# Softmax normalisation and probability transposes in the attention heads, plus filler matmuls around the residual gaps to keep TensorE clocked up

A Trainium2 kernel in raw Bass, reviewed for correctness before it was run.

## The reference

~~~python
import jax, jax.numpy as jnp
from jax import lax
import numpy as np
D_MODEL = 2048
BATCH = 1
SEQ = 256
DEPTH = 2
GRID_W = 64
CTX_LEN = 256
N_MIXERS = 2
MIXER_MLA = 0
MIXER_FOURIER = 1
N_MLA_LAYERS = (DEPTH + 1) // 2
N_FNO_LAYERS = DEPTH // 2
N_HEADS = 16
Q_LORA = 512
KV_LORA = 512
QK_NOPE = 128
QK_ROPE = 64
V_DIM = 128
ROPE_BASE = 10000.0
Q_BLOCK = 128
SM_SCALE = (QK_NOPE + QK_ROPE) ** -0.5
FNO_GROUPS = 8
FNO_GROUP_DIM = D_MODEL // FNO_GROUPS
D_FF = 5632
CONV_W = 3
NORM_EPS = 1e-6
N_MOD = 6
kernel_name = "hybrid_mla_fnet_convffn_dit"
def _rmsnorm(x, g):
    xf = x.astype(jnp.float32)
    y = xf * lax.rsqrt(jnp.mean(xf * xf, axis=-1, keepdims=True) + NORM_EPS)
    return (y * g.astype(jnp.float32)).astype(x.dtype)
def _ada(cond, w, b):
    m = jax.nn.silu(cond) @ w + b
    m = m.reshape(m.shape[:-1] + (N_MOD, D_MODEL))
    return jnp.split(m, N_MOD, axis=-2)
def _modulate(h, shift, scale):
    return h * (1 + scale) + shift
def _axial_rope_tables(n, dtype):
    rows = n // GRID_W
    r, col = jnp.meshgrid(jnp.arange(rows, dtype=jnp.float32),
                          jnp.arange(GRID_W, dtype=jnp.float32), indexing="ij")
    r = r.reshape(-1)
    col = col.reshape(-1)
    half = QK_ROPE // 2
    inv_freq = jnp.power(ROPE_BASE, -jnp.arange(0, half, 2, dtype=jnp.float32) / half)
    ang_r = r[:, None] * inv_freq
    ang_c = col[:, None] * inv_freq
    ang = jnp.concatenate([ang_r, ang_r, ang_c, ang_c], axis=-1)
    return jnp.cos(ang).astype(dtype), jnp.sin(ang).astype(dtype)
def _rotate_axial(u):
    half = QK_ROPE // 2
    q = half // 2
    a1, a2 = u[..., :q], u[..., q:half]
    b1, b2 = u[..., half:half + q], u[..., half + q:]
    return jnp.concatenate([-a2, a1, -b2, b1], axis=-1)
def _apply_rope(u, cos, sin):
    return u * cos + _rotate_axial(u) * sin
def _mla_down(h, w_dqkv):
    d = h @ w_dqkv
    return d[..., :Q_LORA], d[..., Q_LORA:Q_LORA + KV_LORA], d[..., Q_LORA + KV_LORA:]
def _mla_queries(c_q, g_q, w_uq):
    b, n, _ = c_q.shape
    q = (_rmsnorm(c_q, g_q) @ w_uq).reshape(b, n, N_HEADS, QK_NOPE + QK_ROPE)
    return q[..., :QK_NOPE], q[..., QK_NOPE:]
def _mla_keys(c_kv, g_kv, w_ukv):
    b, n, _ = c_kv.shape
    kv = (_rmsnorm(c_kv, g_kv) @ w_ukv).reshape(b, n, N_HEADS, QK_NOPE + V_DIM)
    return kv[..., :QK_NOPE], kv[..., QK_NOPE:]
def _attend(qn, qr, kn, kr, v):
    s = jnp.einsum("bqhd,bkhd->bhqk", qn, kn) + jnp.einsum("bqhr,bkr->bhqk", qr, kr)
    p = jax.nn.softmax(s.astype(jnp.float32) * SM_SCALE, axis=-1).astype(v.dtype)
    return jnp.einsum("bhqk,bkhd->bqhd", p, v)
def _mla(hx, hc, w_dqkv, g_q, g_kv, w_uq, w_ukv, w_o, cos, sin, ctx_out):
    b, n, _ = hx.shape
    cq_x, ckv_x, kr_x = _mla_down(hx, w_dqkv)
    qn_x, qr_x = _mla_queries(cq_x, g_q, w_uq)
    qr_x = _apply_rope(qr_x, cos[None, :, None, :], sin[None, :, None, :])
    kn_x, v_x = _mla_keys(ckv_x, g_kv, w_ukv)
    kr_x = _apply_rope(kr_x, cos[None], sin[None])
    cq_c, ckv_c, kr_c = _mla_down(hc, w_dqkv)
    kn_c, v_c = _mla_keys(ckv_c, g_kv, w_ukv)
    kn = jnp.concatenate([kn_c, kn_x], axis=1)
    kr = jnp.concatenate([kr_c, kr_x], axis=1)
    v = jnp.concatenate([v_c, v_x], axis=1)
    nb = n // Q_BLOCK
    def to_blocks(t):
        return jnp.moveaxis(t.reshape((b, nb, Q_BLOCK) + t.shape[2:]), 1, 0)
    def block(qs):
        qn_b, qr_b = qs
        return _attend(qn_b, qr_b, kn, kr, v)
    o = lax.map(block, (to_blocks(qn_x), to_blocks(qr_x)))
    o = jnp.moveaxis(o, 0, 1).reshape(b, n, N_HEADS * V_DIM)
    yx = o @ w_o
    yc = None
    if ctx_out:
        qn_c, qr_c = _mla_queries(cq_c, g_q, w_uq)
        oc = _attend(qn_c, qr_c, kn_c, kr_c, v_c)
        yc = oc.reshape(b, hc.shape[1], N_HEADS * V_DIM) @ w_o
    return yx, yc
def _fourier_mix(h, w):
    b, n, _ = h.shape
    hg = h.astype(jnp.float32).reshape(b, n, FNO_GROUPS, FNO_GROUP_DIM)
    f = jnp.fft.fft2(hg, axes=(1, 3), norm="ortho").real
    return f.reshape(b, n, D_MODEL).astype(h.dtype) @ w
def _dwconv3(u, w, bias):
    up = jnp.pad(u, ((0, 0), (1, 1), (0, 0)))
    return up[:, :-2] * w[0] + up[:, 1:-1] * w[1] + up[:, 2:] * w[2] + bias
def _conv_ffn(h, w_up, conv_w, conv_b, w_down):
    u = _dwconv3(h @ w_up, conv_w, conv_b)
    val, gate = jnp.split(u, 2, axis=-1)
    return (val * jax.nn.silu(gate)) @ w_down
def setup_inputs(seed: int = 0) -> dict:
    key = jax.random.key(seed)
    ks = jax.random.split(key, 20)
    nrm = jax.random.normal
    f32 = jnp.float32
    D = D_MODEL
    return {
        "x": nrm(ks[0], (BATCH, SEQ, D), f32),
        "c": nrm(ks[1], (BATCH, D), f32),
        "ctx": nrm(ks[2], (BATCH, CTX_LEN, D), f32),
        "c_ctx": nrm(ks[3], (D,), f32),
        "ada_w": nrm(ks[4], (DEPTH, D, N_MOD * D), f32) * D ** -0.5,
        "ada_b": nrm(ks[5], (DEPTH, N_MOD * D), f32) * 0.02,
        "norm1_g": 1.0 + 0.02 * nrm(ks[6], (DEPTH, D), f32),
        "norm2_g": 1.0 + 0.02 * nrm(ks[7], (DEPTH, D), f32),
        "mla_w_dqkv": nrm(ks[8], (N_MLA_LAYERS, D, Q_LORA + KV_LORA + QK_ROPE), f32) * D ** -0.5,
        "mla_q_norm_g": 1.0 + 0.02 * nrm(ks[9], (N_MLA_LAYERS, Q_LORA), f32),
        "mla_kv_norm_g": 1.0 + 0.02 * nrm(ks[10], (N_MLA_LAYERS, KV_LORA), f32),
        "mla_w_uq": nrm(ks[11], (N_MLA_LAYERS, Q_LORA, N_HEADS * (QK_NOPE + QK_ROPE)), f32) * Q_LORA ** -0.5,
        "mla_w_ukv": nrm(ks[12], (N_MLA_LAYERS, KV_LORA, N_HEADS * (QK_NOPE + V_DIM)), f32) * KV_LORA ** -0.5,
        "mla_w_o": nrm(ks[13], (N_MLA_LAYERS, N_HEADS * V_DIM, D), f32) * (N_HEADS * V_DIM) ** -0.5,
        "fno_w": nrm(ks[14], (N_FNO_LAYERS, D, D), f32) * D ** -0.5,
        "ffn_w_up": nrm(ks[15], (DEPTH, D, 2 * D_FF), f32) * D ** -0.5,
        "ffn_conv_w": nrm(ks[16], (DEPTH, CONV_W, 2 * D_FF), f32) * CONV_W ** -0.5,
        "ffn_conv_b": nrm(ks[17], (DEPTH, 2 * D_FF), f32) * 0.02,
        "ffn_w_down": nrm(ks[18], (DEPTH, D_FF, D), f32) * D_FF ** -0.5,
        "final_norm_g": 1.0 + 0.02 * nrm(ks[19], (D,), f32),
    }
def reference(x, c, ctx, c_ctx, ada_w, ada_b, norm1_g, norm2_g, mla_w_dqkv, mla_q_norm_g,
              mla_kv_norm_g, mla_w_uq, mla_w_ukv, mla_w_o, fno_w, ffn_w_up, ffn_conv_w,
              ffn_conv_b, ffn_w_down, final_norm_g):
    n = x.shape[1]
    cos, sin = _axial_rope_tables(n, x.dtype)
    for i in range(DEPTH):
        kind = i % N_MIXERS
        j = i // N_MIXERS
        ctx_later = any(l % N_MIXERS == MIXER_MLA for l in range(i + 1, DEPTH))
        sh1, sc1, g1, sh2, sc2, g2 = _ada(c, ada_w[i], ada_b[i])
        hx = _modulate(_rmsnorm(x, norm1_g[i]), sh1, sc1)
        hc = None
        if kind == MIXER_MLA or ctx_later:
            csh1, csc1, cg1, csh2, csc2, cg2 = _ada(c_ctx, ada_w[i], ada_b[i])
            hc = _modulate(_rmsnorm(ctx, norm1_g[i]), csh1, csc1)
        if kind == MIXER_MLA:
            yx, yc = _mla(hx, hc, mla_w_dqkv[j], mla_q_norm_g[j], mla_kv_norm_g[j], mla_w_uq[j],
                          mla_w_ukv[j], mla_w_o[j], cos, sin, ctx_later)
        else:
            yx = _fourier_mix(hx, fno_w[j])
            yc = _fourier_mix(hc, fno_w[j]) if ctx_later else None
        x = x + g1 * yx
        x = x + g2 * _conv_ffn(_modulate(_rmsnorm(x, norm2_g[i]), sh2, sc2),
                               ffn_w_up[i], ffn_conv_w[i], ffn_conv_b[i], ffn_w_down[i])
        if ctx_later:
            ctx = ctx + cg1 * yc
            ctx = ctx + cg2 * _conv_ffn(_modulate(_rmsnorm(ctx, norm2_g[i]), csh2, csc2),
                                        ffn_w_up[i], ffn_conv_w[i], ffn_conv_b[i], ffn_w_down[i])
    return _rmsnorm(x, final_norm_g)
_drawn_inputs = setup_inputs
def setup_inputs(seed=0):
    import zlib
    import numpy as np
    out = dict(_drawn_inputs(seed))
    spreads = {}
    factors = {'norm1_g': 6.941,
     'norm2_g': 2.841,
     'mla_q_norm_g': 8.0,
     'mla_kv_norm_g': 8.0,
     'ffn_conv_b': 3.589,
     'final_norm_g': 2.922}
    for name, (base, spread) in spreads.items():
        noise = np.random.default_rng([zlib.crc32(name.encode()), seed]).standard_normal(out[name].shape)
        drawn = base * np.exp(spread * noise) if base else spread * noise
        out[name] = __import__('jax').numpy.asarray(drawn.astype(out[name].dtype))
    for name, factor in factors.items():
        out[name] = (out[name] * factor).astype(out[name].dtype)
    return out
~~~

## The kernel before

This version passed the check below.

Parts that the change does not touch are left out, as marked.

~~~python
from contextlib import ExitStack
import numpy as np
import concourse.bass as bass
from concourse import mybir
P = 128
D = 2048
KT = D // P
SEQ = 256
NTOK = 2 * SEQ
HEADS = 16
LORA = 512
LT = LORA // P
ROPE = 64
VD = 128
SM_SCALE = (128 + ROPE) ** -0.5
EPS = 1e-6
D_FF = 5632
FT = D_FF // P
PARTS = (32, 12)
UNIT = P
CH = 8 * UNIT
RING = 4
EARLY_RING = 2 * RING
ARING = 2
GRID_W = 64
FREQS = SEQ // 2 + 1
AB = 2 * FREQS + 6
TABLE_C = 2 * FREQS + 6
TABLE_S, TABLE_MS = TABLE_C + SEQ, TABLE_C + 2 * SEQ
DFT = TABLE_C + 3 * SEQ + 8
QUARTERS = 4
QK = KT // QUARTERS
MODS_EARLY = 2 * QUARTERS
N_EARLY = QUARTERS * KT
C_KR = 4 * QUARTERS
C_HEAD = C_KR + 2
N_HEAD = 2 * HEADS
C_WO = C_HEAD + N_HEAD
C_FFN0 = C_WO + 2 * KT
N_FFN = FT * 4 + FT * KT // 8
C_FNO = C_FFN0 + N_FFN
C_FFN1 = C_FNO + 2 * KT
N_CHUNKS = C_FFN1 + N_FFN
SH1, SC1, G1, SH2, SC2, G2 = range(6)
ADA_BLOCKS = [(G1, 1), (SC2, 1), (SH2, 1), (G2, 2), (6 + SC1, 2), (6 + SH2, 1), (6 + SC2, 1), (6 + G2, 1)]
B_DQKV, B_HEADS, B_WO, B_UP0, B_DOWN0, B_PART0, B_FNO, B_UP1 = range(8)
ADA_AT = [0]
for _first, _n in ADA_BLOCKS:
    ADA_AT.append(ADA_AT[-1] + KT * _n)
N_ADA = ADA_AT[-1]
def backbone(nc, xT, ctxT, cond, ada_late, ada_b, gains, lat_gains, early_w, weights, conv, consts, rope,
             dft, outT):
    f32, f32r = mybir.dt.float32, mybir.dt.float32r
    ALU, ACT, AX = mybir.AluOpType, mybir.ActivationFunctionType, mybir.AxisListType
    es = ExitStack()
    with es:
        base = -(-nc.sbuf_base // 64) * 64
        room = nc.sbuf_usable_end - base
        es.enter_context(nc.sbuf_tensor("arena", [P, (room - 64) // 4], f32))
        cursor = [0]
        def at(name, shape, dtype, offset):
            return nc.alloc_sbuf_tensor_at(name, shape, dtype, offset=base + offset)
        def place(name, shape, dtype=f32):
            offset = cursor[0]
            cursor[0] += -(-4 * int(np.prod(shape[1:])) // 32) * 32
            assert cursor[0] <= room - 64, (name, cursor[0], room)
            return at(name, shape, dtype, offset)
        x = place("x", [P, KT, SEQ])
        h_hi = place("h_hi", [P, KT, SEQ], f32r)
        h_at = cursor[0]
        h_lo = place("h_lo", [P, KT, SEQ], f32r)
        h_pre = at("h_pre", [P, KT, SEQ], f32, h_at)
        cursor[0] += 64
        raw = place("raw", [P, RING, CH])
# ... lines 75 to 84 left out
        sqt = place("sqt", [P, 2, SEQ])
        cq_sq = at("cq_sq", [P, LT, SEQ], f32, rs_at + 4 * NTOK)
        conv_at = cursor[0]
        conv_s = place("conv_s", [P, 2 * FT, 4])
        const_s = place("const_s", [P, 2, P])
        mod = place("mod", [P, 12, KT])
        mod_c = place("mod_c", [P, 2, KT])
        bias_s = place("bias_s", [P, 12, KT])
        gain_s = place("gain_s", [P, 5, KT])
        lgain_s = place("lgain_s", [P, 2, LT])
        scl = place("scl", [P, 5, KT])
        cond_s = place("cond_s", [P, KT, 2])
        silu_c = place("silu_c", [P, KT, 2])
        negmax = place("negmax", [P, 2])
        psum_row = place("psum_row", [P, 2])
        rinv = place("rinv", [P, 2])
        warm = place("warm", [P, 1])
        ada_row = place("ada_row", [P, 2, 512])
        eps = place("eps", [P, 1])
        ident, ones = const_s[:, 0, :], const_s[:, 1, :]
        phase_at = cursor[0] = -(-cursor[0] // 1024) * 1024
        ckv_hi = place("ckv_hi", [P, LT, NTOK], f32r)
        o = cursor[0]
        ckv_lo = place("ckv_lo", [P, LT, NTOK], f32r)
        ckv = at("ckv", [P, LT, NTOK], f32, o)
        cq_hi = place("cq_hi", [P, LT, SEQ], f32r)
        o = cursor[0]
        cq_lo = place("cq_lo", [P, LT, SEQ], f32r)
        cq = at("cq", [P, LT, SEQ], f32, o)
        kr_hi = place("kr_hi", [P, 2, NTOK], f32r)
        kr_mix = place("kr_mix", [P, 2, NTOK], f32r)
        heads_at = cursor[0]
        qn_hi = place("qn_hi", [P, 2, SEQ], f32r)
        qn_lo = place("qn_lo", [P, 2, SEQ], f32r)
        kn_hi = place("kn_hi", [P, 2, NTOK], f32r)
        kn_lo = place("kn_lo", [P, 2, NTOK], f32r)
        v_hi = place("v_hi", [P, 2, 4, 2 * VD], f32r)
        v_lo = place("v_lo", [P, 2, 4, 2 * VD], f32r)
        qr_hi = place("qr_hi", [P, 2, SEQ], f32r)
        qr_mix = place("qr_mix", [P, 2, 2, SEQ], f32r)
        pt_at = cursor[0]
        pt_hi = place("pt_hi", [P, 4, SEQ], f32r)
        pt_lo = place("pt_lo", [P, 4, SEQ], f32r)
        rope_s = place("rope_s", [P, 2 * SEQ + P + 4])
        cos, sin, rot = rope_s[:, 0:SEQ], rope_s[:, SEQ:2 * SEQ], rope_s[:, 2 * SEQ:2 * SEQ + P]
        pairing = rope_s[:, 2 * SEQ + P:]
        early_rows = at("early_rows", [P, 2, 512], f32, phase_at)
        early = [at("early0", [P, RING, CH], f32, ada_at), at("early1", [P, RING, CH], f32, phase_at + 4096)]
        silu_z = at("silu_z", [P, KT, 32], f32, sqt_at)
        hc_hi = at("hc_hi", [P, KT, SEQ], f32r, heads_at)
        ctx_sq = at("ctx_sq", [P, KT, SEQ], f32, heads_at)
        hc_lo = at("hc_lo", [P, KT, SEQ], f32r, heads_at + 4 * KT * SEQ)
        ctx_s = at("ctx_s", [P, KT, SEQ], f32, heads_at + 4 * KT * SEQ)
        kro = at("kro", [P, NTOK], f32, pt_at + 2048)
        krt = at("krt", [P, SEQ], f32, pt_at + 4096)
        assert heads_at + 8 * KT * SEQ <= pt_at + 2048
        prob = at("prob", [P, 2, NTOK], f32, rs_at)
        qraw = at("qraw", [P, SEQ], f32, sqt_at)
        tq = at("tq", [P, SEQ], f32, sqt_at + 4 * SEQ)
        diag = at("diag", [P, 2, P], f32, conv_at)
        cursor[0] = phase_at
        a_hi = place("a_hi", [P, PARTS[0], SEQ], f32r)
        a_lo = place("a_lo", [P, PARTS[0], SEQ], f32r)
        cv = place("cv", [P, 2, 2, SEQ])
        ga = at("ga", [P, SEQ], f32, rs_at + 12 * SEQ)
        acc1 = place("acc1", [P, D])
        cursor[0] = phase_at
        cursor[0] += 64
        ab_hi = place("ab_hi", [P, 2, 2, AB], f32r)
        ab_lo = place("ab_lo", [P, 2, 2, AB], f32r)
        assert cursor[0] <= phase_at + 4 * PARTS[1] * SEQ
        cursor[0] = phase_at + 4 * PARTS[1] * SEQ
        dft_hi = place("dft_hi", [P, 2, DFT], f32r)
        o = cursor[0]
        dft_lo = place("dft_lo", [P, 2, DFT], f32r)
        dft_s = at("dft_s", [P, 2, DFT], f32, o)
        assert cursor[0] <= phase_at + 4 * PARTS[0] * SEQ
        cursor[0] = phase_at + 4 * PARTS[0] * SEQ
        f_hi = place("f_hi", [P, KT, SEQ], f32r)
        f_lo = place("f_lo", [P, KT, SEQ], f32r)
        bank = [es.enter_context(nc.psum_tensor(f"bank{i}", [P, 512], f32)) for i in range(8)]
        sem = lambda name: es.enter_context(nc.semaphore(name))
        raw_in = [sem(f"raw_in{s}") for s in range(RING)]
        ada_in = [sem(f"ada_in{s}") for s in range(ARING)]
        early_in = [sem(f"early_in{s}") for s in range(EARLY_RING)]
        x_in, ctx_in = [[sem(f"{n}_in{r}") for r in range(4)] for n in ("x", "ctx")]
        cond_in, const_in, small_in, conv_in, dft_in = (
            sem(n) for n in ("cond_in", "const_in", "small_in", "conv_in", "dft_in"))
        stored = sem("stored")
        hi_done, lo_done, chunk_used = sem("hi_done"), sem("lo_done"), sem("chunk_used")
        silu_c_done, silu_zero, silu_ready, ada_used, early_used = (
            sem("silu_c_done"), sem("silu_zero"), sem("silu_ready"), sem("ada_used"), sem("early_used"))
        rows_out, rows_turned = sem("rows_out"), sem("rows_turned")
        ada_rows, ada_turned = sem("ada_rows"), sem("ada_turned")
        acc_cleared, ada_summed, mod_done, scl_done = (
            sem("acc_cleared"), sem("ada_summed"), sem("mod_done"), sem("scl_done"))
        sq_done, sqt_done, norm_summed, var_done, std_done, rstd_done = (
            sem(n) for n in ("sq_done", "sqt_done", "norm_summed", "var_done", "std_done", "rstd_done"))
        sq0_done, lat_sq, lat_done, xr_done = sem("sq0_done"), sem("lat_sq"), sem("lat_done"), sem("xr_done")
        eps_set = sem("eps_set")
        pre_done, h_hi_done, h_ready = sem("pre_done"), sem("h_hi_done"), sem("h_ready")
        lat_pre, lat_hi, lat_ready = sem("lat_pre"), sem("lat_hi"), sem("lat_ready")
        kr_taken, kr_rot, kr_step, kr_hi_done, kr_ready, kr_zero = (
            sem("kr_taken"), sem("kr_rot"), sem("kr_step"), sem("kr_hi_done"), sem("kr_ready"), sem("kr_zero"))
        tile_done, tile_taken, y_done, y_free = sem("tile_done"), sem("tile_taken"), sem("y_done"), sem("y_free")
        v_done, v_hi_done, v_taken, kn_done, kn_hi_done, kn_taken, q0_done, qn_hi_done, qn_taken = (
            sem(n) for n in ("v_done", "v_hi_done", "v_taken", "kn_done", "kn_hi_done", "kn_taken", "q0_done", "qn_hi_done",
                             "qn_taken"))
        rq_taken, cos_done, rot_done, sin_done, rope_done, qr_hi_done, qr_moved, qr_ready = (
            sem(n) for n in ("rq_taken", "cos_done", "rot_done", "sin_done", "rope_done", "qr_hi_done",
                             "qr_moved", "qr_ready"))
        s_done, negmax_done, exp_done, rinv_done, diag_done = (
            sem(n) for n in ("s_done", "negmax_done", "exp_done", "rinv_done", "diag_done"))
        t_done, pt_hi_done, pt_ready, o_done, o_hi_done, o_taken = (
            sem(n) for n in ("t_done", "pt_hi_done", "pt_ready", "o_done", "o_hi_done", "o_taken"))
        wide_done, mid_done, left_done, silu_done, gated, a_hi_done, a_ready = (
            sem(n) for n in ("wide_done", "mid_done", "left_done", "silu_done", "gated", "a_hi_done", "a_ready"))
        dft_hi_done, dft_ready, ab_done, ab_hi_done, ab_ready, f_hi_done = (
            sem(n) for n in ("dft_hi_done", "dft_ready", "ab_done", "ab_hi_done", "ab_ready", "f_hi_done"))
        T_UP0, T_DFT = 4, 4 + 2 * FT
        T_UP1 = T_DFT + KT
        Y_WO, Y_FFN0 = 0, KT
        Y_FNO, Y_FFN1 = Y_FFN0 + 2 * KT, Y_FFN0 + 3 * KT
        NRM_KV, NRM_Q, NRM_L0F, NRM_L1, NRM_L1F, NRM_OUT = 2, 3, 4, 5, 6, 7
        H_L0F, H_L1, H_L1F, H_OUT = 32, 48, 64, 80
        SQ_ADDS = KT - 2
        FOURIER_AT = (5, 9, 13)
        WIDE_HI, WIDE_LO = (1, 3, 6, 9, 11, 13), (2, 5, 8, 11, 13, 16)
        PART_ADA = (0, 1, 4, 5)
        SPREAD = ((1, 5), (6, 10), (11, 16))
        MOD_G2 = (MODS_EARLY + 4, MODS_EARLY + 8)
        def one(ap):
            return ap.rearrange("p o n -> p (o n)")
# ... lines 218 to 233 left out
        B_K, B_Q, B_V, B_R = 0, 1, (2, 0), 2
        ROWS_BANK = [7] * len(ADA_BLOCKS)
# ... lines 236 to 238 left out
        def _(sp):
# ... lines 240 to 255 left out
            sp.dma_start(cond_s[:, :, :], cond).then_inc(cond_in, 16)
            sp.dma_start(const_s[:, :, :], consts).then_inc(const_in, 16)
            for r in range(4):
                ks = slice(QK * r, QK * r + QK)
# ... lines 260 to 310 left out
            def ffn(c0, layer):
# ... lines 312 to 321 left out
                if layer == 0:
                    for late, (first, last) in enumerate(SPREAD):
                        with sp.Fori(first, last) as i:
                            up(c0 + 8 * i, ADA_AT[b] + 2 * (i - 1) + late, late % 2)
                        if late < 2:
                            up(c0 + 8 * last, ADA_AT[b] + 2 * (last - 1) + late, late, extra=True)
                else:
                    with sp.Fori(1, 8) as i:
# ... lines 330 to 359 left out
            ffn(C_FFN0, 0)
            sp.wait_ge(tile_taken, T_DFT)
            sp.dma_start(conv_s[:, :, :], conv[1]).then_inc(conv_in, 16)
            square(C_FNO, B_FNO)
# ... lines 364 to 390 left out
        def _(act):
# ... lines 392 to 480 left out
                    .then_inc(v_hi_done, 1)
            def keys_high(m):
                act.wait_ge(*((kn_done, m) if m else (chunk_used, kq_chunk(0) + 1)))
                act.copy(kn_hi[:, m % 2, :], bank[B_K][:, :]).then_inc(kn_hi_done, 1)
            def queries_high(m):
                act.wait_ge(*((chunk_used, kq_chunk(m) + 1) if m else (q0_done, 1)))
                act.mul(qn_hi[:, m % 2, :], bank[B_Q][:, 0:SEQ], SM_SCALE).then_inc(qn_hi_done, 1)
            def rope_take(j):
                act.wait_ge(chunk_used, rope_chunk(j) + 1)
                act.copy(qraw[:, :], bank[B_R][:, 0:SEQ]).then_inc(rq_taken, 1)
            def rope_high(j):
                act.wait_ge(rope_done, j + 1)
                act.copy(qr_hi[:, j % 2, :], tq[:, :]).then_inc(qr_hi_done, 1)
                act.copy(qr_mix[ROPE:P, j % 2, 0, :], tq[0:ROPE, :]).then_inc(qr_moved, 1)
                act.copy(qr_mix[0:ROPE, j % 2, 1, :], tq[ROPE:P, :]).then_inc(qr_moved, 1)
            def exps(n):
                for qt in range(2):
                    act.wait_ge(negmax_done, 2 * n + qt + 1)
                    act.activation(prob[:, qt, :], bank[4 + qt][:, :], ACT.Exp, bias=negmax[:, qt:qt + 1],
                                   accum_out=psum_row[:, qt:qt + 1]).then_inc(exp_done, 1)
            def diagonals(n):
                act.wait_ge(rinv_done, n + 1)
                for qt in range(2):
                    act.mul(diag[:, qt, :], ident, rinv[:, qt:qt + 1]).then_inc(diag_done, 1)
            def probs_high(n):
                for qt in range(2):
                    act.wait_ge(t_done, 2 * n + qt + 1)
                    act.copy(pt_hi[:, :, qt * P:(qt + 1) * P], bank[6 + qt][:, :].rearrange("p (t n) -> p t n", t=4))\
                        .then_inc(pt_hi_done, 1)
            def out_high(n):
                act.wait_ge(o_done, n + 1)
                act.copy(row(h_hi, n), bank[3][:, 0:SEQ]).then_inc(o_hi_done, 1)
            def head_split(c):
                if c <= C_WO + 3:
                    split(c, c)
            def ada_rows_out(b):
                act.wait_ge(ada_summed, b + 1)
                for n in range(ADA_BLOCKS[b][1]):
                    act.copy(ada_row[:, n, :], bank[ROWS_BANK[b] - n][:, :]).then_inc(ada_rows, 1)
            v_high(0, 0)
            v_high(0, 1)
            rope_take(0)
            keys_turned()
            queries_high(0)
            rope_high(0)
            split(C_HEAD + 4, C_HEAD + 4)
            keys_high(0)
            split(C_HEAD + 5, C_HEAD + 5)
            split(C_HEAD + 6, C_HEAD + 6)
            exps(0)
            for n in range(HEADS):
                c, more, j = head_chunk(n), n + 1 < HEADS, n // 2 + 1
                diagonals(n)
                if n % 2 and more:
                    rope_take(j)
                if n:
                    out_high(n - 1)
                if n == HEADS // 2:
                    ada_rows_out(0)
                if n % 2:
                    head_split(c + 4)
                if more:
                    keys_high(n + 1)
                if more:
                    queries_high(n + 1)
                if n % 2 and more:
                    rope_high(j)
                if n % 2 == 0:
                    head_split(c + 4)
                probs_high(n)
                if n % 2 == 0 and n + 2 < HEADS:
                    v_high(j, 0)
                    v_high(j, 1)
# ... lines 554 to 559 left out
            def load_sqrt():
                act.activation(warm[:, :], ones[:, 0:1], ACT.Sqrt)
            def residual_square(Y0, round_, after, m):
                if m == 0:
# ... lines 564 to 590 left out
            def ffn(c0, T0, P0, Y0, layer, after):
                def pair(c, T, Pn, f, j, s):
                    split(c + 4, c0)
                    split(c + 5, c0 + 1)
                    for g in range(2):
# ... lines 596 to 599 left out
                        split(c + 6 + g, c0 + 2 + g)
                    act.wait_ge(tile_taken, T + 2)
                    act.activation(cv[:, s, 1, :], cv[:, s, 1, :], ACT.Silu).then_inc(silu_done, 1)
                    act.wait_ge(gated, Pn + 1)
                    act.copy(row(a_hi, j), ga[:, :]).then_inc(a_hi_done, 1)
                def wide_pairs():
# ... lines 606 to 615 left out
                    for f in range(2):
                        act.wait_ge(tile_taken, T0 + 2 * f + 2)
                        act.activation(cv[:, f, 1, :], cv[:, f, 1, :], ACT.Silu).then_inc(silu_done, 1)
                    for f in range(2):
# ... lines 620 to 666 left out
            def back(g):
                for m in (2 * g, 2 * g + 1):
                    act.wait_ge(tile_done, m + 1)
                    act.copy(f_hi[:, m, :], bank[(T_DFT + m) % 4][:, 0:SEQ]).then_inc(f_hi_done, 1)
            def fourier(g):
                if g < 8:
# ... lines 673 to 686 left out
        def _(dve):
# ... lines 688 to 727 left out
            dve.memset(negmax[:, :], 0.0).then_inc(o_taken, 1)
            dve.memset(rinv[:, :], 0.0).then_inc(tile_taken, 4)
            dve.memset(silu_z[:, :, :], 0.0).then_inc(silu_zero, 1)
            dve.memset(kr_hi[ROPE:P, 0, :].bitcast(f32), 0.0).then_inc(kr_zero, 1)
# ... lines 732 to 839 left out
            def rope_low(j):
                dve.wait_ge(qr_hi_done, j + 1)
                lo_of(qr_mix[0:ROPE, j % 2, 0, :], tq[0:ROPE, :], qr_hi[0:ROPE, j % 2, :], qr_ready)
                lo_of(qr_mix[ROPE:P, j % 2, 1, :], tq[ROPE:P, :], qr_hi[ROPE:P, j % 2, :], qr_ready)
            def maximum(n, qt):
                dve.wait_ge(s_done, 2 * n + qt + 1)
                dve.reduce_max(negmax[:, qt:qt + 1], bank[4 + qt][:, :], axis=AX.X, negate=True).then_inc(negmax_done, 1)
            def inverse(n):
                dve.wait_ge(exp_done, 2 * n + 2)
                dve.reciprocal(rinv[:, :], psum_row[:, :]).then_inc(rinv_done, 1)
            def probs_low(n, qt):
                dve.wait_ge(pt_hi_done, 2 * n + qt + 1)
                lo_of(pt_lo[:, :, qt * P:(qt + 1) * P], bank[6 + qt][:, :].rearrange("p (t n) -> p t n", t=4),
                      pt_hi[:, :, qt * P:(qt + 1) * P], pt_ready)
            def out_low(n):
                dve.wait_ge(o_hi_done, n + 1)
# ... lines 856 to 959 left out
            def ffn(c0, T0, P0, layer):
                dve.wait_ge(conv_in, 16 * (layer + 1))
                def pair(c, Pn, f, j, s, middle=None):
                    split(c + 4, c0 % RING)
                    split(c + 5, (c0 + 1) % RING)
                    for g in range(2):
# ... lines 966 to 973 left out
                        dve.scalar_tensor_tensor(v[:, 0:SEQ - 1], b[:, 1:SEQ], t[:, :, 2], v[:, 0:SEQ - 1],
                                                 ALU.mult, ALU.add).then_inc(tile_taken, 1)
                        split(c + 6 + g, (c0 + 2 + g) % RING)
                    dve.wait_ge(silu_done, Pn + 1)
# ... lines 978 to 995 left out
                def wide_pairs():
                    split(c0 + 8, (c0 + 8) % RING)
                    split(c0 + 9, (c0 + 9) % RING)
                    for f in range(2):
                        for g in range(2):
# ... lines 1001 to 1006 left out
                            dve.scalar_tensor_tensor(v[:, 0:SEQ - 1], b[:, 1:SEQ], taps[:, :, 2], v[:, 0:SEQ - 1],
                                                     ALU.mult, ALU.add).then_inc(tile_taken, 1)
                        split(c0 + 10 + f, (c0 + 10 + f) % RING)
                    for f in range(2):
# ... lines 1011 to 1108 left out
            def back(g):
                for m in (2 * g, 2 * g + 1):
                    dve.wait_ge(f_hi_done, m + 1)
                    lo_of(f_lo[:, m, :], bank[(T_DFT + m) % 4][:, 0:SEQ], f_hi[:, m, :], tile_taken)
            def fourier(g):
                if g < 8:
# ... lines 1115 to 1129 left out
                scales(4, mod[:, 6 + SC2, :], 3, MODS_EARLY + 7)
                dve.wait_ge(scl_done, MODS_EARLY + 3)
            normed(6, H_L1F, 4, 6 + SH2, scale_l1f, wide_splits(C_FFN1))
            ffn(C_FFN1, T_UP1, FT, 1)
            invert(7, SEQ)
            for m in range(KT):
                dve.scalar_tensor_tensor(h_pre[:, m, :], x[:, m, :], gain_s[:, 4, m:m + 1], rstd[:, 0:SEQ],
                                         ALU.mult, ALU.mult).then_inc(pre_done, 1)
        @block.tensor
        def _(pe):
            def product(out, slot, u, hi_part, lo_part, first, last):
                wh = w_hi[:, slot, u * UNIT:(u + 1) * UNIT]
                wl = w_lo[:, slot, u * UNIT:(u + 1) * UNIT]
                pe.matmul(out, wh, hi_part, start=first, stop=False)
                pe.matmul(out, wh, lo_part, start=False, stop=False)
                return pe.matmul(out, wl, hi_part, start=False, stop=last)
            def moving(out, a_h, a_l, b_h, b_l, first, last):
                pe.matmul(out, a_h, b_h, start=first, stop=False)
                pe.matmul(out, a_h, b_l, start=False, stop=False)
                return pe.matmul(out, a_l, b_h, start=False, stop=last)
            def residual_sum(round_):
                pe.wait_ge(sq_done, SQ_ADDS * (round_ + 1))
                pe.matmul(bank[6][:, 0:SEQ], ones, sq[:, 0:SEQ], start=True, stop=False)
                pe.wait_ge(sqt_done, KT * (round_ + 1) - 1)
                pe.matmul(bank[6][:, 0:SEQ], ones, sqt[:, 0, :], start=False, stop=False)
                pe.wait_ge(sqt_done, KT * (round_ + 1))
                pe.matmul(bank[6][:, 0:SEQ], ones, sqt[:, 1, :], start=False, stop=True)\
                    .then_inc(norm_summed, 1)
            def gap_sums(round_, b):
                acc_rows(b)
                residual_sum(round_)
                acc_turn(b)
            def lat_sum(squares, cols, need):
                pe.wait_ge(lat_sq, need)
                for t in range(LT):
                    mm = pe.matmul(bank[6][:, 0:cols], ones, squares[:, t, :], start=(t == 0), stop=(t == LT - 1))
                mm.then_inc(norm_summed, 1)
            def acc_rows(b):
                pe.wait_ge(ada_used, ADA_AT[b + 1])
                for n in range(ADA_BLOCKS[b][1]):
                    for q in range(4):
                        mm = pe.matmul(bank[ROWS_BANK[b] - n][32 * q:32 * q + 32, :], ones[:, 0:32],
                                       (acc0, acc1)[n][:, q * 512:(q + 1) * 512], start=True, stop=True)
                mm.then_inc(ada_summed, 1)
            def acc_turn(b):
                for n in range(ADA_BLOCKS[b][1]):
                    pe.wait_ge(ada_rows, ADA_AT[b] // KT + n + 1)
                    for t in range(4):
                        at_col = n * KT + 4 * t
                        mm = pe.matmul(bank[7][:, at_col:at_col + 4], ada_row[:, n, t * P:(t + 1) * P],
                                       ident[:, 0:P:32], start=True, stop=True)
                mm.then_inc(ada_turned, 1)
            def ada_sum(b):
                acc_rows(b)
                acc_turn(b)
            def turn(g):
# ... lines 1186 to 1189 left out
                for t in range(QK):
                    at_col = 4 * (QK * g + t)
                    mm = pe.matmul(bank[6][:, at_col:at_col + 4], early_rows[:, g % 2, t * P:(t + 1) * P], pairing,
                                   start=True, stop=True)
                mm.then_inc(rows_turned, 1)
            def first_sums(n, r):
                src = (ctx_sq, h_pre)[n]
                pe.wait_ge(sq0_done, 4 * n + r + 1)
                for k in range(QK * r, QK * r + QK):
                    mm = pe.matmul(bank[6][:, n * SEQ:(n + 1) * SEQ], ones, src[:, k, :],
                                   start=(k == 0), stop=(k == KT - 1))
                if r == 3:
# ... lines 1202 to 1259 left out
            def turn_keys():
                pe.wait_ge(kr_taken, 1)
                pe.matmul(bank[7][:, 0:SEQ], rot, kro[:, SEQ:NTOK], start=True, stop=True).then_inc(kr_rot, 1)
            pe.wait_ge(const_in, 16)
            pe.wait_ge(silu_ready, 1)
# ... lines 1265 to 1322 left out
            def rotate(j):
                pe.wait_ge(rq_taken, j + 1)
                pe.matmul(bank[B_R][:, 0:SEQ], rot, qraw[:, :], start=True, stop=True).then_inc(rot_done, 1)
            def scores(m):
                buf, pair = m % 2, (m // 2) % 2
                pe.wait_ge(kn_taken, m + 1)
                pe.wait_ge(qn_taken, m + 1)
                for qt in range(2):
                    rows = slice(qt * P, (qt + 1) * P)
                    out = bank[4 + qt][:, :]
                    q_hi, q_lo = qn_hi[:, buf, rows], qn_lo[:, buf, rows]
                    r_hi, r_mix = qr_hi[:, pair, rows], qr_mix[:, pair, buf, rows]
                    pe.matmul(out, q_lo, kn_hi[:, buf, :], start=True, stop=False)
                    pe.matmul(out, q_hi, kn_lo[:, buf, :], start=False, stop=False)
                    pe.matmul(out, q_hi, kn_hi[:, buf, :], start=False, stop=False)
                    if m % 2 == 0 and qt == 0:
                        pe.wait_ge(qr_moved, 2 * (m // 2 + 1))
                        pe.wait_ge(qr_ready, 2 * (m // 2 + 1))
                    pe.matmul(out, r_mix, kr_mix[:, buf, :], start=False, stop=False)
                    pe.matmul(out, r_hi, kr_hi[:, buf, :], start=False, stop=True).then_inc(s_done, 1)
            def transposes(n):
                for qt in range(2):
                    pe.wait_ge(diag_done, 2 * n + qt + 1)
                    for t in range(4):
                        mm = pe.matmul(bank[6 + qt][:, t * P:(t + 1) * P], prob[:, qt, t * P:(t + 1) * P],
                                       diag[:, qt, :], start=True, stop=True)
                    mm.then_inc(t_done, 1)
            def outputs(n):
                pe.wait_ge(pt_ready, 2 * n + 2)
                pe.wait_ge(o_taken, n + 1)
                pair, v = (n // 2) % 2, slice((n % 2) * VD, (n % 2 + 1) * VD)
                for t in range(4):
                    mm = moving(bank[3][:, 0:SEQ], v_hi[:, pair, t, v], v_lo[:, pair, t, v], pt_hi[:, t, :],
                                pt_lo[:, t, :], t == 0, t == 3)
                mm.then_inc(o_done, 1)
            def wo_part(m, k0, k1):
                for k in range(k0, k1):
                    c = C_WO + 2 * m + k // 8
                    if k % 8 == 0:
                        pe.wait_ge(lo_done, c + 1)
                    pe.wait_ge(o_taken, 2 + k)
                    mm = product(bank[m][:, 0:SEQ], c % RING, k % 8, h_hi[:, k, :], h_lo[:, k, :], k == 0, k == KT - 1)
                    if k == 7 and m == 0:
                        mm.then_inc(chunk_used, 1)
                if k1 == KT:
                    mm.then_inc(chunk_used, 1 + m)
            pe.wait_ge(lat_ready, LT)
            values(0, 0)
            turn_keys()
            values(0, 1)
            pe.wait_ge(lat_ready, 2 * LT)
            rope_queries(0)
            queries(0)
            rotate(0)
            keys(0)
            pe.wait_ge(kr_ready, 2)
            pe.wait_ge(kr_hi_done, 4)
            pe.wait_ge(kr_zero, 2)
            scores(0)
            for n in range(HEADS):
                j, more = n // 2 + 1, n + 1 < HEADS
                if n == HEADS // 2:
                    acc_rows(0)
                if n % 2 and more:
                    rope_queries(j)
                if more:
                    keys(n + 1)
                if n == HEADS // 2:
                    acc_turn(0)
                if n % 2 and more:
                    rotate(j)
                if more:
                    queries(n + 1)
                if n == HEADS // 2:
                    pe.wait_ge(mod_done, MODS_EARLY + 1)
                if not more:
# ... lines 1399 to 1442 left out
            def up(c0, T0, i, turned=None):
                for g in range(4):
                    pe.wait_ge(tile_taken, T0 + 4 * i + g - 3)
                    for k in range(KT):
                        e = 2 * g + k // 8
# ... lines 1448 to 1455 left out
            def ffn(c0, T0, P0, Y0, h0, layer):
                pe.wait_ge(tile_taken, T0)
                wide(c0, T0, h0)
                with pe.Fori(1, PARTS[0] // 2) as i:
# ... lines 1460 to 1487 left out
                    with pe.Fori(0, PARTS[1] // 2) as i:
                        up(c2, T0 + 2 * PARTS[0], i)
                c3 = c2 + 4 * PARTS[1]
                for t in range(KT):
                    pe.wait_ge(y_free, Y0 + KT + t + 1)
                    for k in range(PARTS[1]):
                        u = PARTS[1] * t + k
                        c = c3 + u // 8
                        if u % 8 == 0:
                            pe.wait_ge(lo_done, c + 1)
                        if t == 0:
                            pe.wait_ge(a_ready, P0 + PARTS[0] + k + 1)
                        mm = product(bank[4 + t % 2][:, 0:SEQ], c % RING, u % 8, a_hi[:, k, :], a_lo[:, k, :],
                                     k == 0, k == PARTS[1] - 1)
                        if u % 8 == 7:
                            mm.then_inc(chunk_used, 1)
                    if t % 2 == 0:
                        mm.then_inc(y_done, 1)
            square(C_WO, Y_WO, h_hi, h_lo, first=1)
            gap_sums(0, B_WO)
            ffn(C_FFN0, T_UP0, 0, Y_FFN0, H_L0F, 0)
            residual_sum(1)
            ada_sum(B_PART0)
            def spectrum(g):
                for t in range(2):
                    if g:
                        pe.wait_ge(ab_ready, 2 * g - 1 + t)
                    for k in range(2):
                        tok = slice(t * P, (t + 1) * P)
                        m = 2 * g + k
                        pe.wait_ge(h_ready, H_L1 + m + 1)
                        mm = moving(bank[4 + t][:, 0:2 * FREQS], h_hi[:, m, tok], h_lo[:, m, tok],
                                    dft_hi[:, k, 0:2 * FREQS], dft_lo[:, k, 0:2 * FREQS], k == 0, k == 1)
                    mm.then_inc(ab_done, 1)
            def back(g):
                for m in range(2):
                    T = T_DFT + 2 * g + m
                    pe.wait_ge(tile_taken, T - 3)
                    pe.wait_ge(ab_ready, 2 * g + 2)
                    sine = TABLE_S if m else TABLE_MS
                    for n, (t, part, table) in enumerate(((0, 0, TABLE_C), (1, 0, TABLE_C), (0, FREQS, sine),
                                                          (1, FREQS, sine))):
                        ch = slice(part + m, part + m + P)
                        to = slice(table, table + SEQ)
                        mm = moving(bank[T % 4][:, 0:SEQ], ab_hi[:, g % 2, t, ch], ab_lo[:, g % 2, t, ch],
                                    dft_hi[:, t, to], dft_lo[:, t, to], n == 0, n == 3)
                    mm.then_inc(tile_done, 1)
            pe.wait_ge(dft_ready, 1)
            for g in range(9):
                if g < 8:
                    spectrum(g)
                if g:
                    back(g - 1)
            pe.wait_ge(tile_taken, T_UP1)
            square(C_FNO, Y_FNO, f_hi, f_lo)
            gap_sums(2, B_FNO)
            ffn(C_FFN1, T_UP1, FT, Y_FFN1, H_L1F, 1)
            residual_sum(3)
def tile_blocks(w):
    k, m = w.shape
    return w.reshape(k // P, P, m // P, P).transpose(2, 0, 1, 3)
def as_chunks(blocks):
    return blocks.reshape(-1, 8, P, P).transpose(0, 2, 1, 3).reshape(-1, P, CH)
def weight_stream(w_dqkv, w_uq, w_ukv, w_o, fno_w, w_up, w_down):
    out = np.empty((N_CHUNKS, P, CH), np.float32)
    at = [0]
    def put(chunks):
        out[at[0]:at[0] + len(chunks)] = chunks
        at[0] += len(chunks)
    w_cq = tile_blocks(w_dqkv[:, :LORA])
    w_ckv = tile_blocks(w_dqkv[:, LORA:2 * LORA])
    w_kr = np.concatenate([w_dqkv[:, 2 * LORA:]] * 2, 1)
    for g in range(QUARTERS):
        for e in range(2):
            for w in (w_ckv, w_cq):
                put(as_chunks(w[2 * e:2 * e + 2, QK * g:QK * g + QK]))
    put(as_chunks(tile_blocks(w_kr)[0]))
# ... lines 1565 to 1585 left out
    for layer in range(2):
# ... lines 1587 to 1594 left out
        for n in PARTS:
# ... lines 1596 to 1601 left out
            lo += n
    assert at[0] == N_CHUNKS
    return out
def constants():
    ident_ones = np.stack([np.eye(P), np.ones((P, P))], 1).astype(np.float32)
    half = ROPE // 2
    inv = np.power(np.float32(10000.0), -np.arange(0, half, 2, dtype=np.float32) / np.float32(half))
# ... lines 1609 to 1629 left out
def kernel(**inputs):
# ... lines 1631 to 1664 left out
    for name, a in arrays.items():
        arrays[name] = a = _np.ascontiguousarray(a)
        args.append(nc.dram_tensor(name, a.shape, _mybir.dt.from_np(a.dtype), kind="ExternalInput").ap())
    out = nc.dram_tensor("outT", (P, KT, SEQ), _mybir.dt.float32, kind="ExternalOutput").ap()
# ... lines 1669 to 1673 left out
~~~

## The change

The softmax weights are now normalised in place on ScalarE (`prob` times `rinv`) and turned by real TensorE transposes against the constant identity. Before, they were turned by fp32 matmuls against a per-head diagonal of reciprocals. This removes the `diag` buffer, which shared its bytes with the convolution constants. A helper, `keep_busy`, issues throwaway matmuls into an idle PSUM bank before each FFN and before the second residual sum, so that the array does not fall back to its half-rate clock while it waits for the norm.

~~~diff
--- before.py
+++ after.py
@@ -101,8 +101,9 @@
         warm = place("warm", [P, 1])
         ada_row = place("ada_row", [P, 2, 512])
         eps = place("eps", [P, 1])
         ident, ones = const_s[:, 0, :], const_s[:, 1, :]
+        both_consts = const_s[:, :, :].rearrange("p i n -> p (i n)")
         phase_at = cursor[0] = -(-cursor[0] // 1024) * 1024
         ckv_hi = place("ckv_hi", [P, LT, NTOK], f32r)
         o = cursor[0]
         ckv_lo = place("ckv_lo", [P, LT, NTOK], f32r)
@@ -140,9 +141,8 @@
         assert heads_at + 8 * KT * SEQ <= pt_at + 2048
         prob = at("prob", [P, 2, NTOK], f32, rs_at)
         qraw = at("qraw", [P, SEQ], f32, sqt_at)
         tq = at("tq", [P, SEQ], f32, sqt_at + 4 * SEQ)
-        diag = at("diag", [P, 2, P], f32, conv_at)
         cursor[0] = phase_at
         a_hi = place("a_hi", [P, PARTS[0], SEQ], f32r)
         a_lo = place("a_lo", [P, PARTS[0], SEQ], f32r)
         cv = place("cv", [P, 2, 2, SEQ])
@@ -192,10 +192,10 @@
                              "qn_taken"))
         rq_taken, cos_done, rot_done, sin_done, rope_done, qr_hi_done, qr_moved, qr_ready = (
             sem(n) for n in ("rq_taken", "cos_done", "rot_done", "sin_done", "rope_done", "qr_hi_done",
                              "qr_moved", "qr_ready"))
-        s_done, negmax_done, exp_done, rinv_done, diag_done = (
-            sem(n) for n in ("s_done", "negmax_done", "exp_done", "rinv_done", "diag_done"))
+        s_done, negmax_done, exp_done, rinv_done, prob_done = (
+            sem(n) for n in ("s_done", "negmax_done", "exp_done", "rinv_done", "prob_done"))
         t_done, pt_hi_done, pt_ready, o_done, o_hi_done, o_taken = (
             sem(n) for n in ("t_done", "pt_hi_done", "pt_ready", "o_done", "o_hi_done", "o_taken"))
         wide_done, mid_done, left_done, silu_done, gated, a_hi_done, a_ready = (
             sem(n) for n in ("wide_done", "mid_done", "left_done", "silu_done", "gated", "a_hi_done", "a_ready"))
@@ -497,12 +497,12 @@
                 for qt in range(2):
                     act.wait_ge(negmax_done, 2 * n + qt + 1)
                     act.activation(prob[:, qt, :], bank[4 + qt][:, :], ACT.Exp, bias=negmax[:, qt:qt + 1],
                                    accum_out=psum_row[:, qt:qt + 1]).then_inc(exp_done, 1)
-            def diagonals(n):
+            def normalised_probs(n):
                 act.wait_ge(rinv_done, n + 1)
                 for qt in range(2):
-                    act.mul(diag[:, qt, :], ident, rinv[:, qt:qt + 1]).then_inc(diag_done, 1)
+                    act.mul(prob[:, qt, :], prob[:, qt, :], rinv[:, qt:qt + 1]).then_inc(prob_done, 1)
             def probs_high(n):
                 for qt in range(2):
                     act.wait_ge(t_done, 2 * n + qt + 1)
                     act.copy(pt_hi[:, :, qt * P:(qt + 1) * P], bank[6 + qt][:, :].rearrange("p (t n) -> p t n", t=4))\
@@ -529,9 +529,9 @@
             split(C_HEAD + 6, C_HEAD + 6)
             exps(0)
             for n in range(HEADS):
                 c, more, j = head_chunk(n), n + 1 < HEADS, n // 2 + 1
-                diagonals(n)
+                normalised_probs(n)
                 if n % 2 and more:
                     rope_take(j)
                 if n:
                     out_high(n - 1)
@@ -1146,8 +1146,11 @@
             def moving(out, a_h, a_l, b_h, b_l, first, last):
                 pe.matmul(out, a_h, b_h, start=first, stop=False)
                 pe.matmul(out, a_h, b_l, start=False, stop=False)
                 return pe.matmul(out, a_l, b_h, start=False, stop=last)
+            def keep_busy(n):
+                for _ in range(n):
+                    pe.matmul(bank[3][:, 0:SEQ], ones, both_consts, start=True, stop=True)
             def residual_sum(round_):
                 pe.wait_ge(sq_done, SQ_ADDS * (round_ + 1))
                 pe.matmul(bank[6][:, 0:SEQ], ones, sq[:, 0:SEQ], start=True, stop=False)
                 pe.wait_ge(sqt_done, KT * (round_ + 1) - 1)
@@ -1341,12 +1344,11 @@
                     pe.matmul(out, r_mix, kr_mix[:, buf, :], start=False, stop=False)
                     pe.matmul(out, r_hi, kr_hi[:, buf, :], start=False, stop=True).then_inc(s_done, 1)
             def transposes(n):
                 for qt in range(2):
-                    pe.wait_ge(diag_done, 2 * n + qt + 1)
+                    pe.wait_ge(prob_done, 2 * n + qt + 1)
                     for t in range(4):
-                        mm = pe.matmul(bank[6 + qt][:, t * P:(t + 1) * P], prob[:, qt, t * P:(t + 1) * P],
-                                       diag[:, qt, :], start=True, stop=True)
+                        mm = pe.transpose(bank[6 + qt][:, t * P:(t + 1) * P], prob[:, qt, t * P:(t + 1) * P], ident)
                     mm.then_inc(t_done, 1)
             def outputs(n):
                 pe.wait_ge(pt_ready, 2 * n + 2)
                 pe.wait_ge(o_taken, n + 1)
@@ -1374,8 +1376,9 @@
             rope_queries(0)
             queries(0)
             rotate(0)
             keys(0)
+            keep_busy(0)
             pe.wait_ge(kr_ready, 2)
             pe.wait_ge(kr_hi_done, 4)
             pe.wait_ge(kr_zero, 2)
             scores(0)
@@ -1504,9 +1507,12 @@
                     if t % 2 == 0:
                         mm.then_inc(y_done, 1)
             square(C_WO, Y_WO, h_hi, h_lo, first=1)
             gap_sums(0, B_WO)
+            keep_busy(7)
             ffn(C_FFN0, T_UP0, 0, Y_FFN0, H_L0F, 0)
+            pe.wait_ge(tile_taken, T_DFT)
+            keep_busy(5)
             residual_sum(1)
             ada_sum(B_PART0)
             def spectrum(g):
                 for t in range(2):
@@ -1540,8 +1546,9 @@
                     back(g - 1)
             pe.wait_ge(tile_taken, T_UP1)
             square(C_FNO, Y_FNO, f_hi, f_lo)
             gap_sums(2, B_FNO)
+            keep_busy(7)
             ffn(C_FFN1, T_UP1, FT, Y_FFN1, H_L1F, 1)
             residual_sum(3)
 def tile_blocks(w):
     k, m = w.shape
~~~

## The check

The check is the build for the chip, then a run in the instruction-level simulator with its race detector on. The run must end, and the outputs must be finite and agree with the reference within bounds. The ways it can end:

A. it passes
B. a data race: two accesses to the same memory (SBUF, PSUM or DRAM) that nothing orders, a PSUM bank conflict among them
C. a semaphore race: a wait that different increments can meet, or an increment or clear that is not ordered with a wait and can change what the wait sees
D. deadlock or hang: instructions wait on each other for ever, whether the build finds the cycle, the simulator stops, or the run times out
E. NaN or inf turns up in an output or on the way
F. wrong values: finite, but they differ from the reference by more than the check allows
G. a read of memory that was never written or still holds another tile's data, or an access out of bounds
H. the build refuses the kernel: no space, an operand or instruction that the hardware rules do not allow, or a check of the builder such as low-precision accumulation
I. the chip stops the program with an error

## The review, before the run

**`prob`, now written twice per head.** `exps(n)` writes it on ScalarE, then `normalised_probs(n)` reads and rewrites it on the same engine. Program order alone would not make that read safe.

The line `act.wait_ge(rinv_done, n + 1)` closes it. `inverse(n)` on VectorE first does `dve.wait_ge(exp_done, 2 * n + 2)`, so both Exp instructions have completed before `rinv_done` moves. The in-place multiply uses the same pattern for input and output, so it has no shifted overlap.

**`prob` into TensorE.** `prob_done` gains two per head, and `transposes(n)` waits for `2 * n + qt + 1`. For n = 15, qt = 1 that is 32, which equals the total of 2 × 16. The increment for qt = 0 always comes before the one for qt = 1, so no other increment can meet the wait.

**Reuse of `prob` by the next head.** TensorE read `prob` in the old version too. `probs_high(n)` waits for `t_done` at 2n+1 and 2n+2, and must come before `exps(n + 1)`. That call is in the omitted tail of the loop, which the change does not touch. The same chain, continued through `exp_done`, orders the multiply's read of `rinv` before the next reciprocal.

**The transpose.** Input, identity and output are all fp32, and the shapes are 128×128 into 128 columns of a bank. The PSUM page of the Trainium skill says that transposes write the input dtype uncast, which here is the bank's fp32. Four transposes fill disjoint columns of `bank[6 + qt]` and none accumulates. The last one carries `t_done`, as before. Mathematically P.T·diag(rinv) equals (rinv·P).T, and the new form rounds once per element, so accuracy does not drop.

**`diag` removed.** It lay over `conv_s`, so removing it only relaxes the layout. All uses of `diag` and `diag_done` in the shown code are replaced. A leftover in the omitted lines would be a name error.

**`keep_busy` and bank 3.** This deserves the least trust, because the matmuls carry no wait of their own.

- First call (7): attention's readers of bank 3 are closed by `pe.wait_ge(o_taken, 2 + k)`. At k = 15 that needs 17, which is one from the `negmax` memset plus 16 from `out_low`. If `square` uses bank 3, `residual_sum(0)` inside `gap_sums` waits for `sqt_done` 16. That means every output has been read, added to `x` and squared.
- Second call (5): it stands before `residual_sum(1)`, so the last residual reads may still be running. Those are on `bank[4 + t % 2]`. The up tiles rotate over banks 0 to 3, and tile 91 is on bank 3. The added `pe.wait_ge(tile_taken, T_DFT)` asks for 4 + 88 = 92, which is 4 from the `rinv` memset plus 2·44 tiles of layer 0. Later increments come from `back`, which needs TensorE to move on first. The wait therefore ends, and only the intended increments meet it.
- Third call (7): `pe.wait_ge(tile_taken, T_UP1)` frees the back-transform tiles, and `residual_sum(2)` covers `square(C_FNO…)`.
- `keep_busy(0)` issues nothing.

After each call the next writer of bank 3 is TensorE again, with a starting matmul. The TensorE page says that matmuls start and complete in order. Readers wait for that later matmul, so the filler values are never consumed. No partial sum is left open in bank 3 at any of the three points, so the start flag destroys nothing.

**Filler operands.** `both_consts` is [128, 256] and `ones` is [128, 128], both fp32. They are loaded under `const_in`, which TensorE waits for near its start. No shown alias covers `const_s`, and `ones` and `ident` are used late in the old version as well. The output of 256 fp32 columns fits one bank.

**Deadlock.** The only new wait is `tile_taken` ≥ 92. The last down-projection already waits for `a_ready` on all 44 gated rows, so every up tile has been taken by then. No cycle appears.

Chances: A 0.89, B 0.04, C 0.01, D 0.01, E 0.005, F 0.015, G 0.005, H 0.02, I 0.005.

Forecast: A

## The result

The version passed the check. It also gave the right result on a Trainium2 chip.

## Why

The check passed and the chip result was right. The orderings below are read from the code. No run with a wait left out is shown, so each statement of what would otherwise go wrong is reasoning, not something run.

**The in-place multiply.** `act.mul(prob[:, qt, :], prob[:, qt, :], rinv[:, qt:qt + 1])` reads what the Exp wrote on the same engine. The order comes through VectorE. `dve.wait_ge(exp_done, 2 * n + 2)` stands before the reciprocal that raises `rinv_done`, and ScalarE then does `act.wait_ge(rinv_done, n + 1)`. Without that wait the multiply could use the previous head's reciprocals, or read `prob` before the Exp had finished.

**Multiply to transpose.** Each head adds two to `prob_done`, and `pe.wait_ge(prob_done, 2 * n + qt + 1)` asks for one per query tile. The last value waited for is 32, the total over 16 heads. ScalarE may still be scaling the second half of `prob` while TensorE turns the first, but those are different free-dimension ranges of the tile (`prob[:, 0, :]` and `prob[:, 1, :]`), on the same partitions.

**Normalised exactly once.** The scale moved from the moving operand into `prob`, and the operand became `ident`. Had `diag` stayed as the second operand beside the scaled `prob`, each weight would have carried `rinv` twice and come out finite but wrong. The buffer, its semaphore and the wait were changed together.

**Filler in bank 3.** `keep_busy` carries no wait, so each call leans on what TensorE has waited for before it.

- Before the first FFN, `pe.wait_ge(o_taken, 2 + k)` has reached 17 at k = 15. That is one from the `negmax` memset and one for each of the 16 heads. `residual_sum(0)` has also waited for `sqt_done` of 16.
- Before `residual_sum(1)`, `pe.wait_ge(tile_taken, T_DFT)` asks for 92, which is 4 from the `rinv` memset plus 88 tiles of layer 0.
- Before the second FFN, `pe.wait_ge(tile_taken, T_UP1)` asks for 108, which adds the 16 back-transform tiles. `residual_sum(2)` follows inside `gap_sums`.

The bank number matters most at the second call. The down-projection writes `bank[4 + t % 2]`, and nothing shown makes TensorE wait for its last readers until `residual_sum(1)`. By the shown code, filler in bank 4 or 5 at that point could have raced them.

Filler values are not meant to reach a reader. After the second call, `back` starts bank 3 afresh with its start flag, and its readers wait for `tile_done`. After the other two calls the next writer comes in the FFN, whose `wide` is left out; that it also starts afresh is inferred, and the right outputs agree with it. Bank 6, where the residual sum accumulates, is not touched by the filler.

**What is not settled.** The 92 wait may be redundant. The last down-projection already waits for all 44 rows through `a_ready`, and each row follows a ScalarE wait on its pair's `tile_taken`. No run without the 92 wait is shown.

No timing is shown either, so whether the filler or the new transposes gain speed is open. `keep_busy(0)` issues nothing. Some increments, such as the one at the end of `out_low`, stand in omitted lines, and their counts are inferred from the waits. The calls of `wo_part` and the banks that `square` uses are omitted too.

## On a chip

The check's race detector covers PSUM bank conflicts between accesses that nothing orders. On a chip, the PSUM page of the Trainium skill says, two engines on one bank and quadrant at once end in an error, with wrong reads or dropped writes in most cases, not in a stall. Here the chip run gave the right result, so nothing of that kind showed; it does not show how much slack there is around the filler matmuls, which carry no wait of their own.

## The review in hindsight

The forecast was right. The deciding step was to treat `keep_busy` as the place of least trust and to find a wait in front of every call: 17 for `o_taken`, 92 for `tile_taken`, then `T_UP1`. It also noticed that the second call stands before `residual_sum(1)`, while reads of banks 4 and 5 may still be running, and that the filler uses bank 3.

The `prob` chain through `exp_done` and `rinv_done` was closed with the two waits that order it, not with program order.

One step could have been joined up. The deadlock paragraph says that `a_ready` means "every up tile has been taken by then". As far as the shown code goes, the same fact already guards bank 3 at the second call, so the new wait looks like a second guard and not the only one. This does not alter the forecast.

## What to carry to other kernels

When throwaway matmuls are added to fill an idle gap, treat each call as a real write to its PSUM bank: find the last accesses to that bank by other engines, reads and writes, and the wait that TensorE has already passed for them. Check also that no accumulation is open in that bank and quadrant, and that the next real matmul there starts fresh. When a scale factor moves from one operand to another, check that the old factor, its buffer and its semaphore all go, and that the new in-place write is ordered after the write before it by a semaphore wait or an explicit drain, not by program order on one engine.
